# A change to a kernel

A Trainium2 kernel in raw Bass. Each change is traced through the code before it is run; then its result is given, and at the end why.

## The inputs

From the reference program:

~~~python
D_MODEL = 2048
BATCH = 1
SEQ = 512
DEPTH = 1
GRID_W = 64
CTX_LEN = 256
EPS = 1e-6
A_HEADS = 8
A_DK = 128
A_DV = 128
A_W = A_HEADS * A_DV
A_CONV = 5
A_CHUNK = 64
B_HEADS = 8
B_KV = 2
B_HD = 128
B_W = B_HEADS * B_HD
Q_BLOCK = 128
ROPE_THETA = 10000.0
CONV_CH = 2 * A_HEADS * A_DK + A_W
IN_COLS = 2 * A_HEADS * A_DK + 2 * A_W + 4 * A_HEADS + 2 * B_W + 2 * B_KV * B_HD + 2 * D_MODEL
kernel_name = 'hybrid_gdn_gqa_dit_block'
_drawn_inputs = setup_inputs
def setup_inputs(seed: int = 0) -> dict:
    key = jax.random.key(seed)
    ks = jax.random.split(key, 18)
    f32 = jnp.float32
    nrm = lambda k, shape, s: jax.random.normal(k, shape, f32) * s
    dt = jnp.exp(jax.random.uniform(ks[9], (DEPTH, 2, A_HEADS), f32,
                                    minval=float(np.log(1e-3)), maxval=float(np.log(1e-1))))
    return {
        'x': nrm(ks[0], (BATCH, SEQ, D_MODEL), 1.0),
        'c': nrm(ks[1], (BATCH, D_MODEL), 1.0),
        'ctx': nrm(ks[2], (BATCH, CTX_LEN, D_MODEL), 1.0),
        'c_ctx': nrm(ks[3], (D_MODEL,), 1.0),
        'w_mod': nrm(ks[4], (DEPTH, D_MODEL, 3 * D_MODEL), 0.5 * D_MODEL ** -0.5),
        'b_mod': nrm(ks[5], (DEPTH, 3 * D_MODEL), 0.01),
        'norm_w': 1.0 + nrm(ks[6], (DEPTH, D_MODEL), 0.02),
        'w_in': nrm(ks[7], (DEPTH, D_MODEL, IN_COLS), D_MODEL ** -0.5),
        'conv_w': nrm(ks[8], (DEPTH, A_CONV, CONV_CH), A_CONV ** -0.5),
        'a_log': jnp.log(jax.random.uniform(ks[10], (DEPTH, 2, A_HEADS), f32, minval=1.0, maxval=16.0)),
        'dt_bias': dt + jnp.log(-jnp.expm1(-dt)),
        'a_norm_w': 1.0 + nrm(ks[11], (DEPTH, A_DV), 0.02),
        'q_norm_w': 1.0 + nrm(ks[12], (DEPTH, B_HD), 0.02),
        'k_norm_w': 1.0 + nrm(ks[13], (DEPTH, B_HD), 0.02),
        'w_proj_a': nrm(ks[14], (DEPTH, A_W, D_MODEL), A_W ** -0.5),
        'w_proj_b': nrm(ks[15], (DEPTH, B_W, D_MODEL), B_W ** -0.5),
        'w_out': nrm(ks[16], (DEPTH, D_MODEL, D_MODEL), D_MODEL ** -0.5),
    }
def setup_inputs(seed=0):
    import zlib
    import numpy as np
    out = dict(_drawn_inputs(seed))
    spreads = {}
    factors = {'ctx': 5.595,
     'c_ctx': 4.62,
     'b_mod': 8.0,
     'norm_w': 8.0,
     'a_log': 2.847,
     'a_norm_w': 8.0,
     'q_norm_w': 8.0,
     'k_norm_w': 8.0}
    for name, (base, spread) in spreads.items():
        noise = np.random.default_rng([zlib.crc32(name.encode()), seed]).standard_normal(out[name].shape)
        drawn = base * np.exp(spread * noise) if base else spread * noise
        out[name] = __import__('jax').numpy.asarray(drawn.astype(out[name].dtype))
    for name, factor in factors.items():
        out[name] = (out[name] * factor).astype(out[name].dtype)
    return out
~~~

## The kernel

This version passes the check below. Parts that the changes do not touch are left out, as marked.

~~~python
from contextlib import ExitStack
import numpy as np
import concourse.bass as bass
from concourse import mybir
P = 128
DM = 2048
SEQ = 512
CTX = 256
TOK = SEQ + CTX
HEADS = 8
CONV = 5
KV = 2
HD = 128
KT = DM // P
LT = SEQ // P
CT = CTX // P
# ... lines 17 to 22 stand in the diff
COL_BQ, COL_BKV, COL_BZ, COL_BR = 4128, 5152, 5664, 6688
IDENT, LE, GE, GT, LT_, ONES, EYE32, NEG32 = 0, 128, 256, 384, 512, 640, 768, 800
SEL = NEG32 + 64
NCONST = SEL + 8
QUARTERS = 1.5 * 2 ** 21
def shape_constants():
    a = np.arange(P)
    t, i = a[:, None], a[None, :]
    parts = [t == i, t <= i, t >= i, t > i, t < i, np.ones((P, P), bool)]
    r, j = (a % 32)[:, None], np.arange(32)[None, :]
    parts.append(r == j)
    parts.append(-1.0 * (r > j))
    parts.append(-1.0 * (r < j))
    parts.append(t % 32 == np.arange(8)[None, :])
    consts = np.concatenate(parts, axis=1).astype(np.float32)
    assert consts.shape == (P, NCONST)
# ... lines 39 to 81 left out
        at = [n for n, p in enumerate(pieces) if p["g"] == gi]
# ... lines 83 to 87 left out
    at, end = {}, 0
# ... lines 89 to 126 left out
def build(nc, x, c, ctx, c_ctx, w_mod, b_mod, norm_w, w_in, conv_w, a_log, dt_bias, a_norm_w, q_norm_w,
# ... lines 128 to 130 left out
    GROUPS, PIECES = projection_plan()
    UNITS, PAIRS, AT_KK, KK_END, N_SLOTS = scan_plan()
    N_UNITS, N_LAT = len(UNITS), sum(u["lat"] for u in UNITS)
    NP = len(PIECES)
# ... lines 135 to 139 left out
    PAS = [gi for gi, g in enumerate(GROUPS) if g["kind"] == "pa"]
    G_BKV = G_AB + 1
    GATES = [gi for gi, g in enumerate(GROUPS) if g["kind"] == "gate"]
    BQS = [gi for gi, g in enumerate(GROUPS) if g["kind"] == "bq"]
    OUTS = [gi for gi, g in enumerate(GROUPS) if g["kind"] == "out"]
    N_GATE0 = GROUPS[GATES[0]]["first"]
    N_BQ0 = GROUPS[BQS[0]]["first"]
    N_PA0 = GROUPS[PAS[0]]["first"]
    N_MERGE0 = GROUPS[PAS[-1]]["last"] + 1
    N_OUT0 = GROUPS[OUTS[0]]["first"]
    N_FIN = N_GATE0 + 1 + -(-KK_END // 4)
    assert N_FIN + 15 <= N_BQ0, N_FIN - N_BQ0
    whole = [p["kind"] in ("mod", "ab") for p in PIECES]
    parts_made = np.cumsum([not w for w in whole]).tolist()
    SPLIT = [n for n in range(NP) if not whole[n]]
    mods_made = np.cumsum([p["kind"] == "mod" for p in PIECES]).tolist()
    MOD_AT = [n for n in range(NP) if PIECES[n]["kind"] == "mod"]
# ... lines 157 to 163 stand in the diff
    LOADS = []
    for n in range(NP):
        if n not in EARLY_AT and n != BRIDGE:
            LOADS.append(n)
        LOADS += [MOD_AT[m] + 1 for m in EARLY if n == MOD_AT[m - 8]]
        LOADS += [BRIDGE] * (n == MOD_AT[58])
    assert sorted(LOADS) == list(range(NP))
    RING_AT = [n for n in range(NP) if PIECES[n]["kind"] != "mod"]
    MODG = [dict(k0=2 * (q // 4), nk=2, col=2 * DM + 512 * (q % 4), width=512, kind="mod") for q in range(32)]
    MODG_AT = [N_FIN + r for r in (1, 2, 3, 4, *range(7, 11), *(11 + 2 * (i // 3) + (i % 3 == 2) for i in range(24)))]
    assert MODG_AT[-1] < GROUPS[BQS[0]]["last"]
    X_AT = [1 + 2 * t for t in range(NT)]
    COLS_AT = [g["last"] + 2 for g in MODS[:-1]] + [MODS[-1]["last"]]
    MODV_AT = [n + 1 for n in COLS_AT]
    H_AT = [max(MODV_AT[gi], X_AT[-1] + 6) for gi, g in enumerate(MODS) if g["scale"]]
# ... lines 179 to 190 stand in the diff
    def at(name, shape, off, dt=f32):
        return nc.alloc_sbuf_tensor_at(name, shape, dt, offset=base + off)
    consts = at("consts", [P, NCONST], A_CONST)
    beyond = [at(f"beyond{d}", [P, P], A_MASKS + 512 * d) for d in (0, 1)]
    small_top = [A_SMALL]
    def small(name, shape):
        n = int(np.prod(shape[1:])) * 4
        n = (n + 31) // 32 * 32
        t = at(name, shape, small_top[0])
        small_top[0] += n
        assert small_top[0] <= A_RING, small_top[0] - A_RING
        return t
    cols = small("cols", [P, 97])
    convw = small("convw", [P, 120])
    stat = small("stat", [P, 16])
    beta = small("beta", [P, NT * 16])
    betar = beta
    off_wrow = small_top[0]
    gdec = small("gdec", [P, NT * 16])
    crow = small("crow", [P, NT * 16])
    ngr = small("ngr", [P, NT * 16])
    off_dec = small_top[0]
    DEC = small("decays", [P, NT * 2, 3, 8])
    rk = small("rk", [P, 48])
    rq = small("rq", [P, 32])
    alog = small("alog", [P, 16])
    dtb = small("dt_bias_rows", [P, 16])
    sc2 = small("silu_c", [P, KT, 2])
    wrow = at("w_rows", [P, 256], off_wrow)
    ssq_o = at("ssq_o", [P, 32], off_dec)
# ... lines 221 to 229 stand in the diff
    raw_mod = [at(f"w_raw_mod{i}", [P, 1024], a) for i, a in enumerate(A_MODS)]
    RING_MOD = len(raw_mod)
    hc_hi = at("hc_hi", [P, KT, CTX], A_C, f32r)
    hc_lo = at("hc_lo", [P, KT, CTX], A_C + 16384, f32r)
    xnT = at("xnT", [P, KT, TOK], A_G)
    A_X = [A_G + 49152, A_G + 57344, A_H + 8192, A_H + 16384, A_H + 40960, A_H + 49152]
    xt = [at(f"x_rows{t}", [P, DM], a) for t, a in enumerate(A_X)]
    junk = at("junk", [P, DM], A_T)
    rows = at("rows", [97, P], A_T + 8192)
    crows = at("conv_rows", [120, P], A_T + 8704)
    modv = at("mod_vec", [P, 2, KT, 2], A_T + 9216)
    mrow = at("mod_rows", [P, 512], A_T + 9728)
    G_Q, G_K, G_V, G_O = A_G, A_G + 16384, A_G + 32768, A_G + 49152
    qT = at("qT", [P, HEADS, SEQ], G_Q)
    kTl = at("kT_latent", [P, HEADS, SEQ], G_K)
    vl = at("v_latent", [P, LT, 1024], G_V)
# ... lines 246 to 280 left out
    gsum_all = at("gate_sums", [P, DM], A_H + 22528)
    pa_gate = [at(f"pa_gates{i}", [P, 512], A_H + 53248 + 2048 * i) for i in range(2)]
    pa_out = [at(f"pa_stage{i}", [P, 512], A_H + 57344 + 2048 * i) for i in range(2)]
    sqj = at("square_out", [P, P], A_T + 12288)
    q_hi = at("att_q_hi", [P, HEADS, SEQ], A_H, f32r)
    q_lo = at("att_q_lo", [P, HEADS, SEQ], G_V + 16384, f32r)
    k_hi = at("att_k_hi", [P, KV, TOK], A_H + 16384, f32r)
    k_lo = [at(f"att_k_lo{kv}", [P, TOK], (A_H + 30720, A_MASKS)[kv], f32r) for kv in range(KV)]
    v_hl = at("att_v", [P, NT, 512], A_C + 16384, f32r)
    pt_hi = at("probsT_hi", [P, NT, SEQ], A_H + 34816, f32r)
    pt_lo_a = at("probsT_lo_a", [P, 4, SEQ], A_T, f32r)
    pt_lo_b = at("probsT_lo_b", [P, 2, SEQ], G_V + 12288, f32r)
    pt_lo_c = at("probsT_lo_c", [P, NT, SEQ], A_H, f32r)
    atmp = [at(f"a_tmp{i}", [P, 512], A_C + 2048 * i) for i in range(2)]
    probs = [at(f"probs{i}", [P, TOK], A_H + 47104 + 3072 * i) for i in range(2)]
# ... lines 296 to 298 left out
    btmp = at("b_tmp", [P, 512], A_H + 63488)
# ... lines 300 to 305 left out
    m_hi = at("m_hi", [P, KT, SEQ], A_H, f32r)
    m_lo = at("m_lo", [P, KT, SEQ], A_H + 32768, f32r)
# ... lines 308 to 321 left out
    with ExitStack() as stack:
        PS = stack.enter_context(nc.psum_tensor("psum", [P, 8 * 512], f32))
        sems = {}
        def S(name):
            if name not in sems:
                sems[name] = stack.enter_context(nc.semaphore(name))
            return sems[name]
        def bank(b, n=512, off=0):
# ... lines 330 to 340 left out
        def v_of(head, tile):
            t = vl[:, tile] if tile < LT else vc[:, tile - LT]
            return t[:, head * P:(head + 1) * P]
        HALF_BLOCKS = [[(64 * b + 32 * d, 64 * b + 32 * (1 - d)) for b in (0, 1)] for d in (0, 1)]
        def unit_col(d, tile, head):
            return tile * 16 + d * 8 + head
        def src_of(p):
            w = {"pa": w_proj_a, "merge": w_proj_b, "out": w_out, "mod": w_mod}.get(p["kind"], w_in)
            return w[0, p["k0"] * P:(p["k0"] + p["nk"]) * P, p["col"]:p["col"] + p["width"]].rearrange(
                "(t p) n -> p t n", p=P)
        def part(t, p):
            return t[:, 0:p["nk"] * p["width"]]
        def part3(t, p):
            return part(t, p).rearrange("p (t n) -> p t n", n=p["width"])
        def raw_of(n):
            if PIECES[n]["kind"] == "mod":
# ... lines 357 to 363 stand in the diff
                eng.wait_ge(S("mod_evac"), gi - 1)
            if g["kind"] == "conv" and gi - G_CONV0 >= 2:
                eng.wait_ge(S("conv_raw"), 2 * (gi - G_CONV0 - 1))
            if g["kind"] == "ab":
                eng.wait_ge(S("v_evac"), 8)
            if g["kind"] == "bkv":
                eng.wait_ge(S("conv_raw"), 24)
            if g["kind"] == "gate":
                k = GATES.index(gi)
                if k < 2:
                    eng.wait_ge(S("kv_evac"), 2 * k + 2)
                else:
                    eng.wait_ge(S("gate_evac"), 2 * (k - 1))
                if k >= GATES_FIRST:
                    eng.wait_ge(S("bq_evac"), LT)
            if g["kind"] == "bq":
# ... lines 380 to 405 left out
        def _(sp):
# ... lines 407 to 438 left out
            def scan_transfers(kk):
                for u in UNITS:
                    i = u["i"]
                    if kk == u["at"] + 2:
                        sp.wait_ge(S("k_rows"), i + 1)
                        sp.dma_start(kr_scr[i], KR[:].rearrange("p d u n -> p d (u n)")).then_inc(S("k_rows_out"), 16)
                    if kk == u["at"] + 4:
                        for d in (0, 1):
                            sp.wait_ge(S("L"), 2 * i + d + 1)
                        sp.dma_start(l_scr[i], LL[:].rearrange("p d u n -> p d (u n)")).then_inc(S("l_out"), 16)
                    if kk == u["at"] + 8:
                        sp.wait_ge(S("diagonal"), i + 1)
                        sp.dma_start(block_in[i].rearrange("e p j -> p e j"),
                                     DIAG[:].rearrange("p d u j -> p (d u) j")).then_inc(S("block_in"), 16)
                    if u["lat"] and kk == u["at"] + 6:
                        for d in (0, 1):
                            sp.wait_ge(S("scoresT"), 2 * u["li"] + d + 1)
                        sp.dma_start(at_scr[u["li"]], AT[:].rearrange("p d u n -> p d (u n)")).then_inc(
                            S("scores_out"), 16)
                if kk == PAIRS[0]["at"] - 9:
                    sp.wait_ge(S("diagonal"), N_UNITS)
                    sp.wait_ge(S("l_out"), 16 * N_UNITS)
                    load_L(0)
                    sp.wait_ge(S("k_rows_out"), 16 * N_UNITS)
                    load_k_rows(0)
                if kk == PAIRS[0]["at"] - 7:
                    sp.wait_ge(S("block_in"), 16 * N_UNITS)
                    load_unit(0)
                    sp.wait_ge(S("scores_out"), 16 * N_LAT)
                for p, pr in enumerate(PAIRS[:-1]):
                    after = PAIRS[p + 1]
                    if kk == pr["at_correct5"] + 1:
                        load_unit(p + 1)
                    if kk == pr["at_couple6"] + 1:
                        load_L(p + 1)
                    if after["lat"] and kk == pr["at_z"] + 2:
                        load_scores(p + 1)
                    if not after["last"] and kk == pr["at_z"] + 3:
                        load_k_rows(p + 1)
            sp.dma_start(consts[:], consts_in).then_inc(S("const_in"), 16)
            for n in LOADS:
                p = PIECES[n]
                if p["kind"] == "mod":
                    m = mods_made[n] - 1
# ... lines 483 to 489 stand in the diff
                    else:
                        sp.wait_ge(S("w_hi"), parts_made[before])
                        sp.wait_ge(S("w_lo"), parts_made[before])
# ... lines 493 to 499 stand in the diff
            for i in range(4):
                sp.wait_ge(S(f"out_dma{i}"), 16 * 3)
                sp.wait_ge(S(f"out_last{i}"), 16)
        @block.gpsimd
        def _(pool):
            pool.wait_ge(S("rows_in"), 80)
            for t in range(NT):
                if t >= 2:
                    pool.wait_ge(S(f"x_in{t % 2}"), 16 * (t // 2))
                src = x[0, t * P:(t + 1) * P, :] if t < LT else ctx[0, (t - LT) * P:(t - LT + 1) * P, :]
                pool.dma_start(xt[t][:], src).then_inc(S(f"x_in{t % 2}"), 16)
            pool.dma_start(alog[:], a_log[0].rearrange("d h -> (d h)").partition_broadcast(P)).then_inc(S("alog_in"), 16)
            pool.dma_start(dtb[:], dt_bias[0].rearrange("d h -> (d h)").partition_broadcast(P)).then_inc(S("alog_in"), 16)
            pool.wait_ge(S("h_lo"), 2 * KT)
            for i in range(2):
                pool.memset(rawc[i][:], 0.0).then_inc(S("zeroed"), 1)
            pool.wait_ge(S("prep"), 6)
            pool.dma_start(cum_scr, cumT[:]).then_inc(S("cum_out"), 16)
            pool.wait_ge(S("cum_out"), 16)
            pool.wait_ge(S("w_used"), N_GATE0)
# ... lines 520 to 609 left out
            def modg_load(q):
                if q >= 2:
                    pool.wait_ge(S("modg_used"), 2 * (q - 1))
                pool.dma_start(part3(raw_modg[q % 2], MODG[q]), src_of(MODG[q])).then_inc(S(f"modg_in{q % 2}"), 16)
# ... lines 614 to 645 left out
            pool.wait_ge(S("w_used"), N_PA0)
# ... lines 647 to 666 left out
                gates_load(m)
            for j in range(3):
                for t in range(LT):
                    pool.wait_ge(S("out_ready"), 4 * j + t + 1)
                    pool.dma_start(out[0, t * P:(t + 1) * P, 512 * j:512 * j + 512], ost[t][:]).then_inc(
                        S(f"out_dma{t}"), 16)
        @block.scalar
        def _(act):
            link = [0]
            def ln(ins):
                link[0] += 1
                ins.then_inc(S("act_chain"), 1)
                act.wait_ge(S("act_chain"), link[0])
            def hi_part(n):
                if n >= NP or whole[n]:
                    return
# ... lines 683 to 691 stand in the diff
                    act.wait_ge(S("x_ssq"), t)
                act.activation(junk[:], xt[t][:], ACT.Square, accum_out=stat[:, t:t + 1]).then_inc(S("x_ssq"), 1)
            def x_std(t):
                act.wait_ge(S("x_var"), t + 1)
                act.activation(stat[:, 8 + t:9 + t], stat[:, t:t + 1], ACT.Sqrt).then_inc(S("x_std"), 1)
            def x_columns(t):
                for q4 in range(4):
                    n = 4 * t + q4
                    act.wait_ge(S("xt_ready"), n + 1)
                    act.activation(xnT[:, 4 * q4:4 * q4 + 4, t * P:(t + 1) * P], bank4(n % 4), ACT.Copy).then_inc(
                        S("xt_evac"), 1)
            def h_hi_parts(j):
                for k in range(4 * j, 4 * j + 4):
                    act.wait_ge(S("h_ready"), k + 1)
                    act.activation(h_hi[:, k, :], xnT[:, k, 0:SEQ], ACT.Copy)
                    act.activation(hc_hi[:, k, :], xnT[:, k, SEQ:TOK], ACT.Copy).then_inc(S("h_hi"), 1)
            def conv_raw(ci):
                it = ITEMS[ci]
                g = CONVS[it["g"]]
                act.wait_ge(S("w_used"), g["last"] + 1)
# ... lines 712 to 716 left out
                lat = act.activation(rawc[ci % 2][:, 2:2 + SEQ], bank(b0 + it["j"]), ACT.Copy)
                if it["what"] == "q":
                    lat.then_inc(S("conv_raw"), 1)
                else:
                    act.activation(rawc[ci % 2][:, 518:774], bank(b0 + 2, 256, 256 * it["j"]), ACT.Copy).then_inc(
# ... lines 722 to 736 left out
            def prepare(slot):
                k, u = slot["kind"], UNITS[slot["item"]]
                i = u["i"]
                if k == "kt":
# ... lines 741 to 743 left out
                    for d in (0, 1):
                        for w in range(4):
                            h = 4 * u["half"] + w
                            ins = act.activation(KR[:, d, w, :], bank4(7)[:, w, :], ACT.Copy,
# ... lines 748 to 767 left out
            def diagonal_blocks(p):
                for d in (0, 1):
# ... lines 770 to 774 left out
                    for q in range(4):
                        act.activation(YY[d][32 * q:32 * q + 32, :, 32 * q:32 * q + 32], YC[d][32 * q:32 * q + 32],
                                       ACT.Copy)
                    for q in (2 * d, 2 * d + 1):
                        c = 32 * (q % 2)
                        ins = act.activation(X64[32 * q:32 * q + 32, :, c:c + 32], XC[d][32 * q:32 * q + 32], ACT.Copy)
                    ins.then_inc(S("diag"), 1)
            def scan(slot):
# ... lines 783 to 785 left out
                for d in (0, 1):
                    ps = bank4(4 + 2 * d + slot["i"] % 2)
                    done = S(f"gd{d}")
                    if k == "correct6":
                        act.wait_ge(S(f"gy{d}"), slot["pair"] + 1)
                        for u in range(4):
                            col = unit_col(d, pr["tiles"][d], 4 * pr["half"] + u)
                            ins = act.activation(YY[d][:, u, :], YY[d][:, u, :], ACT.Copy, scale=betar[:, col:col + 1])
                        ins.then_inc(done, 1)
                    elif k == "z":
                        act.wait_ge(S(f"gp{d}"), slot["i"] + 1)
                        act.activation(ZZ[d][:], ps, ACT.Copy).then_inc(done, 1)
            def bq_rows(j):
                act.wait_ge(S("w_used"), GROUPS[BQS[j]]["last"] + 1)
                act.wait_ge(S("a_lo"), HEADS)
                act.wait_ge(S("gsum_spill"), 64)
                for t in range(LT):
                    act.activation(bqr[:, t, 512 * j:512 * j + 512], bank(4 * j + t), ACT.Copy).then_inc(S("bq_evac"), 1)
            spills = [0]
            def gate_rows(n, j):
# ... lines 806 to 811 left out
                if j == 0:
                    act.wait_ge(S("w_used"), n)
# ... lines 814 to 841 left out
            for n in range(N_PA0):
                if n == N_GATE0:
                    act.wait_ge(S("conv_done"), 24)
                    act.wait_ge(S("prep"), 5)
                    for t in range(NT):
                        if t < NT - 1:
                            act.wait_ge(S("kv_rows_mm"), t + 1)
                        else:
                            act.wait_ge(S("w_used"), GROUPS[G_BKV]["last"] + 1)
                        act.activation(kvst[t][:], bank(t), ACT.Copy).then_inc(S("kv_evac"), 1)
                for m in range(NP):
                    if SPLIT_AT[m] == n:
                        hi_part(m)
# ... lines 855 to 861 left out
                for gi, g in enumerate(MODS):
                    if n == g["last"] + 1:
                        act.wait_ge(S("w_used"), n)
                        if gi:
                            act.wait_ge(S("mod_cols_mm"), gi)
                        act.activation(mrow[:], bank(6 + gi % 2), ACT.Copy).then_inc(S("mod_rows"), 1)
# ... lines 868 to 890 left out
                if 7 <= r < 11:
                    for h in (2 * (r - 7), 2 * (r - 7) + 1):
                        act.wait_ge(S("a_tmp"), h + 1)
                        act.activation(a_hi[:, h, :], atmp[h % 2][:], ACT.Copy).then_inc(S("a_hi"), 1)
# ... lines 895 to 907 left out
                if n == GROUPS[G_BKV]["first"] + 4:
                    act.wait_ge(S("w_used"), GROUPS[G_AB]["last"] + 1)
                    act.wait_ge(S("conv_done"), 24)
                    act.activation(ab_c[:, 0:SEQ], bank(6), ACT.Copy)
                    act.activation(ab_c[:, SEQ:TOK], bank(7, 256, 256), ACT.Copy).then_inc(S("ab_cols"), 1)
                if n == GROUPS[G_BKV]["first"] + 5:
# ... lines 914 to 917 left out
                    act.wait_ge(S("prep"), 1)
# ... lines 919 to 922 left out
                    act.wait_ge(S("prep"), 3)
# ... lines 924 to 930 left out
                if n == N_GATE0:
# ... lines 932 to 942 left out
            def q_columns(h, b):
                act.wait_ge(S("qt_ready"), h + 1)
                act.activation(q_hi[:, h, :], bank(b), ACT.Copy).then_inc(S("qt_evac"), 1)
            act.wait_ge(S("w_used"), N_PA0)
            act.wait_ge(S("kt_ready"), 2)
            act.activation(k_hi[:, 0, :], PS[:, 2048:2048 + TOK], ACT.Copy)
            act.activation(k_hi[:, 1, 512:TOK], bank(5, 256, 256), ACT.Copy).then_inc(S("kt_evac"), 1)
            q_columns(0, 6)
            act.activation(k_hi[:, 1, 0:512], bank(7), ACT.Copy).then_inc(S("kt_evac"), 1)
            gate_rows(N_PA0, 0)
            gate_rows(N_PA0, 1)
            def att_exp(i):
                act.wait_ge(S("negmax"), i + 1)
                if i >= 2:
                    act.wait_ge(S("pt_ready"), i - 1)
                act.activation(probs[i % 2][:], PS[:, (i % 2) * 1024:(i % 2) * 1024 + TOK], ACT.Exp,
                               bias=nmax[:, i:i + 1], scale=HD ** -0.5, accum_out=rsum[:, i:i + 1]).then_inc(
                    S("exp_done"), 1)
            att_exp(0)
# ... lines 962 to 968 stand in the diff
                    att_exp(i + 1)
                if qt == 0 and h >= 1:
                    act.wait_ge(S("pv_done"), h)
                act.wait_ge(S("pt_ready"), i + 1)
                act.activation(pt_hi[:, :, qt * P:(qt + 1) * P],
                               PS[:, 2048:2048 + TOK].rearrange("p (t n) -> p t n", t=NT), ACT.Copy).then_inc(
                    S("pt_evac"), 1)
                if i == 1:
                    act.activation(v_hl[:, :, 0:256], kvr[:, :, 256:512], ACT.Copy).then_inc(S("kt_evac"), 1)
# ... lines 978 to 989 stand in the diff
                        act.wait_ge(S("m_tmp"), m + 1)
                        act.activation(m_hi[:, m, :], mtmp[2 * (m % 2)][:], ACT.Copy).then_inc(S("m_hi"), 1)
        @block.vector
        def _(dve):
            link = [0]
            def ln(ins):
                link[0] += 1
                ins.then_inc(S("dve_chain"), 1)
                dve.wait_ge(S("dve_chain"), link[0])
            def lo_part(n):
                if n >= NP or whole[n]:
# ... lines 1001 to 1007 stand in the diff
            dve.wait_ge(S("const_in"), 16)
            for d, m in enumerate((GE, LE)):
                dve.tensor_scalar(beyond[d][:], consts[:, m:m + P], -1.0, -1e30, ALU.add, ALU.mult).then_inc(S("beyond"), 1)
            dve.wait_ge(S("rowsT"), 1)
            dve.tensor_copy(cols[:], bank(0, 97)).then_inc(S("cols"), 1)
            def x_var(t):
                dve.wait_ge(S("x_ssq"), t + 1)
                dve.tensor_scalar(stat[:, t:t + 1], stat[:, t:t + 1], 1.0 / DM, EPS, ALU.mult, ALU.add).then_inc(
                    S("x_var"), 1)
            def x_norm(t):
                dve.wait_ge(S("x_std"), t + 1)
                ln(dve.reciprocal(stat[:, 8 + t:9 + t], stat[:, 8 + t:9 + t]))
                dve.tensor_scalar(xt[t][:], xt[t][:], stat[:, 8 + t:9 + t], None, ALU.mult).then_inc(
                    S("xn"), 1)
            def mod_columns(gi):
# ... lines 1023 to 1184 left out
            def out_rows(j):
                if j < 3:
                    dve.wait_ge(S("w_used"), GROUPS[OUTS[j]]["last"] + 1)
# ... lines 1188 to 1266 left out
            def modg_sums(q):
# ... lines 1268 to 1270 left out
                a, w = gsum[q % 4], part3(raw_modg[q % 2], MODG[q])
# ... lines 1272 to 1278 left out
            for n in range(N_PA0):
                for m in range(NP):
                    if SPLIT_AT[m] == n:
                        lo_part(m)
# ... lines 1283 to 1336 left out
                if n == GROUPS[G_BKV]["first"] + 5:
# ... lines 1338 to 1345 left out
                    dve.tensor_tensor(ab_t[1][:], ab_t[0][:], ab_t[1][:], ALU.min).then_inc(S("prep"), 1)
# ... lines 1347 to 1362 left out
                    dve.tensor_tensor(ab_t[1][:], gdec[:], ab_t[0][:], ALU.subtract).then_inc(S("prep"), 1)
                    dve.wait_ge(S("item_pe"), 24)
                    ln(dve.tensor_scalar(rk[:], bank(7, 48), EPS, None, ALU.add))
                    dve.tensor_scalar(rq[:], bank(7, 32, 48), EPS, None, ALU.add).then_inc(S("prep"), 1)
# ... lines 1367 to 1374 left out
                if n == GROUPS[G_BKV]["first"] + 7:
                    dve.wait_ge(S("prep_mm"), 2)
                    dve.tensor_copy(gdec[:].rearrange("p (t d h) -> p t d h", d=2, h=8),
                                    bank(6, NT * 16, NT * 48).rearrange("p (t d h) -> p t d h", d=2, h=8)).then_inc(
                        S("prep"), 1)
                    dve.wait_ge(S("prep"), 4)
# ... lines 1381 to 1386 left out
                    dve.tensor_tensor(DEC[:, :, 1, :], DEC[:, :, 1, :], alpha[:].rearrange("p (a h) -> p a h", h=8),
                                      ALU.mult).then_inc(S("prep"), 1)
                    dve.wait_ge(S("prep_mm"), 3)
                    dve.tensor_copy(cumT[:], bank(7, P, 128)[0:NT * 16]).then_inc(S("prep"), 1)
# ... lines 1391 to 1409 left out
            def pa_gated(m):
                dve.wait_ge(S("w_used"), N_PA0 + m + 1)
# ... lines 1412 to 1435 left out
            dve.tensor_tensor(k_lo[1][:, 512:TOK], bank(5, 256, 256), k_hi[:, 1, 512:TOK].bitcast(f32),
                              ALU.subtract).then_inc(S("att_lo"), 1)
            att_max(0)
            for i in range(32):
                dve.wait_ge(S("exp_done"), i + 1)
                ln(dve.reciprocal(rsum[:, i:i + 1], rsum[:, i:i + 1]))
                dve.tensor_scalar(probs[i % 2][:], probs[i % 2][:], rsum[:, i:i + 1], None, ALU.mult).then_inc(
                    S("p_norm"), 1)
                if i:
                    pt_lo_part(i - 1)
                if i < 31:
                    att_max(i + 1)
                if i % 4 == 2 and i // 4 < 7:
                    q_lo_part(i // 4 + 1, 6)
                if i % 4 == 1 and i >= 5:
                    b_gated(i // 4 - 1)
# ... lines 1452 to 1458 stand in the diff
                    dve.wait_ge(S("kt_evac"), 3)
# ... lines 1460 to 1471 stand in the diff
                        dve.tensor_copy(grow[:, 512 * q:512 * q + 512], bank(4 + q)).then_inc(S("grow_evac"), 1)
                e = n - N_MERGE0
                if e >= 2 and e % 2 == 0 and e // 2 <= 8:
                    j = e // 2 - 1
                    for m in (2 * j, 2 * j + 1):
                        dve.wait_ge(S("w_used"), n)
                        dve.wait_ge(S(f"gates_in{m % 4}"), 32 * (m // 4 + 1))
                        if m >= 2:
                            dve.wait_ge(S("m_lo"), m - 1)
                        t0, t1 = mtmp[2 * (m % 2)], mtmp[2 * (m % 2) + 1]
                        dve.tensor_tensor(t1[:], bank(2 * (j % 4) + m % 2), gsig[m % 4][:, 1, :], ALU.mult).then_inc(
                            S("m_psum"), 1)
                        dve.wait_ge(S("m_psum"), m + 1)
                        dve.tensor_tensor(t0[:], gsig[m % 4][:, 0, :], t1[:], ALU.add).then_inc(S("m_tmp"), 1)
                    for m in (2 * j, 2 * j + 1):
                        dve.wait_ge(S("m_hi"), m + 1)
# ... lines 1488 to 1493 left out
        def _(pe):
# ... lines 1495 to 1622 left out
                            ins = pe.matmul(ps[:, u, :], YY[d][:, u, :], RR[d][:, u, :], start=True, stop=True)
                        elif k == "qs":
                            ins = pe.matmul(ps[:, u, :], qT[:, h, tile * P:(tile + 1) * P], SS[:, d, h, :], start=True, stop=True)
                        elif k == "az":
                            ins = pe.matmul(ps[:, u, :], AT[:, d, u, :], ZZ[d][:, u, :], start=True, stop=True)
                        elif k == "kz":
                            ins = pe.matmul(ps[:, u, :], KR[:, d, u, :], ZZ[d][:, u, :], start=True, stop=True)
                    ins.then_inc(S(f"gp{d}"), 1)
            def piece(n, halves=(0, 1), ks=None):
                p = PIECES[n]
                gi = p["g"]
                g = GROUPS[gi]
                first, last = n == g["first"], n == g["last"]
                ins = None
                kind = p["kind"]
                if kind == "pa":
# ... lines 1639 to 1645 stand in the diff
                    if 1 in halves:
                        ins.then_inc(S("w_used"), 1)
                    return
                if first and (not ks or ks[0] == 0):
                    accs_free_needed(pe, gi)
                if whole[n]:
                    place, loaded, count = raw_of(n)
                    pe.wait_ge(loaded, count)
                    if kind == "ab":
                        for dst, parts in ((bank(6), (h_hi, h_lo)), (bank(7, 256, 256), (hc_hi, hc_lo))):
                            for k0 in range(0, KT, 4):
                                for v, h_ in enumerate(parts):
                                    for q in range(4):
                                        ins = pe.matmul(dst[32 * q:32 * q + 32], part3(place, p)[:, k0 + q, :],
                                                        h_[:, k0 + q, :].bitcast(f32), start=k0 == 0 and v == 0,
                                                        stop=k0 == KT - 4 and v == 1)
                        ins.then_inc(S("w_used"), 1)
                        return
                    b0 = 6 + gi % 2
                    if first and gi < 2:
                        pe.wait_ge(S("rows_zero"), gi + 1)
                    for kk in range(p["nk"]):
                        k = p["k0"] + kk
                        c0 = 32 * (k % 4)
                        ins = pe.matmul(bank(b0)[c0:c0 + 2], sc2[:, k, :], part3(place, p)[:, kk, :],
                                        start=k < 4, stop=k >= KT - 4)
                    ins.then_inc(S("w_used"), 1)
# ... lines 1673 to 1679 stand in the diff
                            k = p["k0"] + kk
                            if t < LT:
                                l = (h_hi[:, k, t * P:(t + 1) * P], h_lo[:, k, t * P:(t + 1) * P])
                            else:
                                l = (hc_hi[:, k, (t - LT) * P:(t - LT + 1) * P], hc_lo[:, k, (t - LT) * P:(t - LT + 1) * P])
                            ins = three(bank(t), l, (wh[:, kk, :], wl[:, kk, :]), False, kk == p["nk"] - 1)
                        ins.then_inc(S("kv_rows_mm") if t < NT - 1 else S("w_used"), 1)
                    return
                if gi == BQS[0] and first:
                    for pair in ((0, 1), (2, 3)):
                        if pair[0]:
                            pe.wait_ge(S("gate_evac"), 2 * GATES_FIRST)
                        for kk in range(p["nk"]):
                            k = p["k0"] + kk
                            for t in pair:
                                ins = three(bank(t), (h_hi[:, k, t * P:(t + 1) * P], h_lo[:, k, t * P:(t + 1) * P]),
                                            (wh[:, kk, :], wl[:, kk, :]), kk == 0, False)
                    ins.then_inc(S("w_used"), 1)
                    return
                if n == NP - 1:
                    b0 = 4 * (g["j"] % 2)
                    for t in range(LT):
                        for kk in range(p["nk"]):
                            k = p["k0"] + kk
                            ins = three(bank(b0 + t), (m_hi[:, k, t * P:(t + 1) * P], m_lo[:, k, t * P:(t + 1) * P]),
                                        (wh[:, kk, :], wl[:, kk, :]), False, kk == p["nk"] - 1)
                        ins.then_inc(S("last_rows"), 1)
                    return
                for kk in ks or range(p["nk"]):
# ... lines 1709 to 1714 left out
                    if kind in ("conv", "gate", "merge"):
                        src = (h_hi, h_lo)
                        b0 = 3 * ((gi - G_CONV0) % 2)
                        if kind == "gate":
                            b0 = 2 * (GATES.index(gi) % 2)
                        if kind == "merge":
                            src = (b_hi, b_lo)
                            b0 = 2 * (g["j"] % 4)
                            if g["j"] == 0:
                                pe.wait_ge(S("b_lo"), k + 1)
                        for j in (0, 1):
                            w = (wh[:, kk, j * P:(j + 1) * P], wl[:, kk, j * P:(j + 1) * P])
                            ins = three(bank(b0 + j), w, (src[0][:, k, :], src[1][:, k, :]), st, sp_)
                        if kind == "conv" and g["what"] != "q":
                            for j in (0, 1):
                                w = (wh[:, kk, j * P:(j + 1) * P], wl[:, kk, j * P:(j + 1) * P])
                                ins = three(bank(b0 + 2, 256, 256 * j), w, (hc_hi[:, k, :], hc_lo[:, k, :]),
                                            st and j == 0, sp_, shared=True)
                        if kind == "gate":
                            if kk == p["nk"] - 1:
                                ins.then_inc(S("w_used"), 1)
                            if n == N_GATE0 + 1 and kk == 0:
                                pe.wait_ge(S("prep"), 5)
                                pe.wait_ge(S("kv_evac"), NT)
                            for s in slots_at(n, kk):
                                if "item" in s:
                                    prepare(s)
                                else:
                                    scan(s)
                    elif kind in ("bkv", "bq", "out"):
                        b0 = {"out": 4 * (g.get("j", 0) % 2), "bq": 4 * g.get("half", 0)}.get(kind, 0)
                        for t in range(NT if kind == "bkv" else LT):
                            if kind == "out":
                                l = (m_hi[:, k, t * P:(t + 1) * P], m_lo[:, k, t * P:(t + 1) * P])
                            elif t < LT:
                                l = (h_hi[:, k, t * P:(t + 1) * P], h_lo[:, k, t * P:(t + 1) * P])
                            else:
                                l = (hc_hi[:, k, (t - LT) * P:(t - LT + 1) * P], hc_lo[:, k, (t - LT) * P:(t - LT + 1) * P])
                            ins = three(bank(b0 + t), l, (wh[:, kk, :], wl[:, kk, :]), st, sp_)
                if kind != "gate" and kk == p["nk"] - 1:
                    ins.then_inc(S("w_used"), 1)
            def q_transposes(h, b):
# ... lines 1757 to 1768 left out
            for n in range(N_PA0):
                if n == N_PA0 - 1:
# ... lines 1771 to 1808 left out
                if n == GROUPS[G_BKV]["first"] + 6:
                    pe.wait_ge(S("prep"), 2)
# ... lines 1811 to 1820 left out
                if n == GROUPS[G_BKV]["first"] + 7:
                    pe.wait_ge(S("prep"), 4)
                    pe.transpose(bank(7, P, 128)[0:NT * 16], gdec[:], ident).then_inc(S("prep_mm"), 1)
            def scores(i):
# ... lines 1825 to 1833 left out
                q = tuple(part[:, h, qt * P:(qt + 1) * P] for part in (q_hi, q_lo))
# ... lines 1835 to 1850 left out
            for i in range(32):
                h, qt = divmod(i, 4)
                half_first = i == 0 or qt == 3
                if half_first:
                    piece(N_PA0 + i // 2, (i % 2,))
# ... lines 1856 to 1863 left out
                if not half_first:
                    piece(N_PA0 + i // 2, (i % 2,))
# ... lines 1866 to 1872 left out
                ins.then_inc(S("pt_ready"), 1)
            piece(N_MERGE0)
            values(HEADS - 1)
            for n in range(N_MERGE0, NP):
                if n > N_MERGE0:
                    piece(n)
                if n == N_MERGE0 + 1:
                    pe.wait_ge(S("pt_lo"), 32)
                    pe.wait_ge(S("b_tmp"), HEADS)
                    pe.wait_ge(S("pa_mul"), 16)
                    pe.wait_ge(S("gsum_in"), 16)
                    for q in range(4):
                        pe.matmul(bank(4 + q), ones, gsum_all[:, 512 * q:512 * q + 512], start=True, stop=True).then_inc(
                            S("grow_mm"), 1)
INPUTS = ["x", "c", "ctx", "c_ctx", "w_mod", "b_mod", "norm_w", "w_in", "conv_w", "a_log", "dt_bias", "a_norm_w",
          "q_norm_w", "k_norm_w", "w_proj_a", "w_proj_b", "w_out"]
# ... lines 1889 to 1895 stand in the diff
    out = nc.dram_tensor("out_dram", (1, SEQ, DM), mybir.dt.float32, kind="ExternalOutput").ap()
    build(nc, *args, out)
    return run_bass_kernel_spmd(nc, [arrays], core_ids=[0]).results[0]["out_dram"]
~~~

## The check

Each version is built for the chip and then run in the instruction-level simulator with its race detector on. The run must end, and the outputs must be finite and agree with the reference within bounds. A version can fail by a data race, a semaphore race, a deadlock, NaN or inf, wrong values, a read of memory that it has not written, or a refusal by the build. The simulator fills memory that was never written with NaN and refuses most reads of bytes that still belong to an earlier tile.

## Change 1, to the kernel above

~~~diff
--- before.py
+++ after.py
@@ -17,6 +17,7 @@
 NT = LT + CT
 EPS = 1e-6
 GRID_W = 64
+SPLITS = 3
 ROPE_THETA = 10000.0
 COL_AQ, COL_AK, COL_AV, COL_AZ = 0, 1024, 2048, 3072
 COL_AB = 4096
@@ -157,7 +158,7 @@
     EARLY_AT = [MOD_AT[m] + 1 for m in EARLY]
     BRIDGE = MOD_AT[63] + 1
     BEFORE_LAST = {MOD_AT[63]: (BRIDGE, 0)} | {MOD_AT[m - 6 + 2 * kk]: (MOD_AT[m] + 1, kk) for m in EARLY for kk in range(3)}
-    SPLIT_AT = [n - 1 for n in range(NP)]
+    SPLIT_AT = [n - 2 if n > MOD_AT[-1] + 3 else n - 1 for n in range(NP)]
     for m in EARLY:
         SPLIT_AT[MOD_AT[m] + 1] = MOD_AT[m - 8]
     SPLIT_AT[BRIDGE] = MOD_AT[59]
@@ -179,12 +180,12 @@
     H_PARTS_AT = [a + 1 for a in H_AT[:-1]] + [H_AT[-1]]
     def slots_at(n, q):
         return AT_KK.get(4 * (n - N_GATE0 - 1) + q, []) if N_GATE0 < n < N_BQ0 else []
-    base = 16512
+    base = 4224
     A_CONST, A_SMALL, A_RING = 0, 6688, 11104
     A_MASKS = 4 * NCONST
     A_X64 = A_MASKS + 1024
     assert A_X64 + 1024 <= A_SMALL
-    A_H = A_RING + 24576
+    A_H = A_RING + 12288 * SPLITS
     A_C = A_H + 65536
     A_G = A_C + 32768
     A_T = A_G + 65536
@@ -221,9 +222,9 @@
     ssq_a = at("ssq_a", [P, 44], off_dec + 128)
     nmax = at("neg_max", [P, 32], off_dec + 320)
     rsum = at("row_sum", [P, 32], off_dec + 448)
-    raw = [at(f"w_raw{i}", [P, 1024], A_RING + 4096 * i) for i in range(2)]
-    whi = [at(f"w_hi{i}", [P, 1024], A_RING + 8192 + 4096 * i, f32r) for i in range(2)]
-    wlo = [at(f"w_lo{i}", [P, 1024], A_RING + 16384 + 4096 * i, f32r) for i in range(2)]
+    raw = [at(f"w_raw{i}", [P, 1024], A_RING + 4096 * i) for i in range(SPLITS)]
+    whi = [at(f"w_hi{i}", [P, 1024], A_RING + 4096 * (SPLITS + i), f32r) for i in range(SPLITS)]
+    wlo = [at(f"w_lo{i}", [P, 1024], A_RING + 4096 * (2 * SPLITS + i), f32r) for i in range(SPLITS)]
     h_hi = at("h_hi", [P, KT, SEQ], A_H, f32r)
     h_lo = at("h_lo", [P, KT, SEQ], A_H + 32768, f32r)
     A_MODS = [A_H + 24576, A_H + 28672, A_H + 57344, A_H + 61440, A_C + 12288, A_C + 28672]
@@ -357,7 +358,7 @@
                 m = mods_made[n] - 1
                 return raw_mod[m % RING_MOD], S(f"w_in_mod{m % RING_MOD}"), 16 * (m // RING_MOD + 1)
             r = n - mods_made[n]
-            return raw[r % 2], S(f"w_in{r % 2}"), 16 * (r // 2 + 1)
+            return raw[r % SPLITS], S(f"w_in{r % SPLITS}"), 16 * (r // SPLITS + 1)
         def accs_free_needed(eng, gi):
             g = GROUPS[gi]
             if g["kind"] == "mod" and gi >= 2:
@@ -483,7 +484,7 @@
                     before = MOD_AT[m - RING_MOD] if m >= RING_MOD else None
                 else:
                     r = n - mods_made[n]
-                    before = RING_AT[r - 2] if r >= 2 else None
+                    before = RING_AT[r - SPLITS] if r >= SPLITS else None
                 if before is not None:
                     if whole[before]:
                         sp.wait_ge(S("w_used"), before + 1)
@@ -493,7 +494,7 @@
                 place, loaded, _ = raw_of(n)
                 sp.dma_start(part3(place, p), src_of(p)).then_inc(loaded, 16)
                 for q in range(4):
-                    scan_transfers(4 * (n - 3 - N_GATE0 - 1) + q)
+                    scan_transfers(4 * (n - 4 - N_GATE0 - 1) + q)
             for t in range(LT):
                 sp.wait_ge(S("out_ready"), 12 + t + 1)
                 sp.dma_start(out[0, t * P:(t + 1) * P, 1536:2048], ost[t][:]).then_inc(S(f"out_last{t}"), 16)
@@ -683,9 +684,9 @@
                 p, i = PIECES[n], parts_made[n] - 1
                 place, loaded, count = raw_of(n)
                 act.wait_ge(loaded, count)
-                if i >= 2:
-                    act.wait_ge(S("w_used"), SPLIT[i - 2] + 1)
-                act.activation(part(whi[i % 2], p), part(place, p), ACT.Copy).then_inc(S("w_hi"), 1)
+                if i >= SPLITS:
+                    act.wait_ge(S("w_used"), SPLIT[i - SPLITS] + 1)
+                act.activation(part(whi[i % SPLITS], p), part(place, p), ACT.Copy).then_inc(S("w_hi"), 1)
             def x_square(t):
                 act.wait_ge(S(f"x_in{t % 2}"), 16 * (t // 2 + 1))
                 if t > 0:
@@ -962,7 +963,7 @@
             for i in range(32):
                 h, qt = divmod(i, 4)
                 if i % 2 == 0:
-                    hi_part(N_PA0 + i // 2 + 1)
+                    hi_part(N_PA0 + i // 2 + 2)
                 if qt == 2 and h < 7:
                     q_columns(h + 1, 6)
                 if i < 31:
@@ -978,12 +979,12 @@
                 if qt == 1 and h >= 1:
                     act.wait_ge(S("b_tmp"), h)
                     act.activation(b_hi[:, h - 1, :], btmp[:], ACT.Copy).then_inc(S("b_hi"), 1)
-            hi_part(N_MERGE0 + 1)
+            hi_part(N_MERGE0 + 2)
             act.wait_ge(S("b_tmp"), HEADS)
             act.activation(b_hi[:, HEADS - 1, :], btmp[:], ACT.Copy).then_inc(S("b_hi"), 1)
             for n in range(N_MERGE0, NP):
                 if n > N_MERGE0:
-                    hi_part(n + 1)
+                    hi_part(n + 2)
                 j = n - N_MERGE0 - 2
                 if j >= 0 and j % 2 == 0 and j // 2 < 8:
                     for m in (j, j + 1):
@@ -1001,7 +1002,7 @@
                     return
                 p, i = PIECES[n], parts_made[n] - 1
                 dve.wait_ge(S("w_hi"), i + 1)
-                dve.tensor_tensor(part(wlo[i % 2], p), part(raw_of(n)[0], p), part(whi[i % 2], p).bitcast(f32),
+                dve.tensor_tensor(part(wlo[i % SPLITS], p), part(raw_of(n)[0], p), part(whi[i % SPLITS], p).bitcast(f32),
                                   ALU.subtract).then_inc(S("w_lo"), 1)
             for b in (6, 7):
                 dve.memset(bank(b), 0.0).then_inc(S("rows_zero"), 1)
@@ -1452,7 +1453,7 @@
                 if i % 2:
                     pa_gated(i // 2)
                 else:
-                    lo_part(N_PA0 + i // 2 + 1)
+                    lo_part(N_PA0 + i // 2 + 2)
                 if i % 4 == 1 and i >= 5:
                     b_lo_part(i // 4 - 1)
                 if i == 2:
@@ -1460,12 +1461,12 @@
                     dve.tensor_tensor(v_hl[:, :, 256:512], kvr[:, :, 256:512], v_hl[:, :, 0:256].bitcast(f32),
                                       ALU.subtract).then_inc(S("att_lo"), 1)
             pt_lo_part(31)
-            lo_part(N_MERGE0 + 1)
+            lo_part(N_MERGE0 + 2)
             b_gated(HEADS - 1)
             b_lo_part(HEADS - 1)
             for n in range(N_MERGE0, NP):
                 if n > N_MERGE0:
-                    lo_part(n + 1)
+                    lo_part(n + 2)
                 if n == N_MERGE0 + 2:
                     for q in range(4):
                         dve.wait_ge(S("grow_mm"), q + 1)
@@ -1639,7 +1640,7 @@
                     if 0 in halves:
                         accs_free_needed(pe, gi)
                         pe.wait_ge(S("w_lo"), parts_made[n])
-                    wh, wl = (part3(w[(parts_made[n] - 1) % 2], p) for w in (whi, wlo))
+                    wh, wl = (part3(w[(parts_made[n] - 1) % SPLITS], p) for w in (whi, wlo))
                     for half in halves:
                         for kk in range(4 * half, 4 * half + 4):
                             ins = three(bank(7), (wh[:, kk, :], wl[:, kk, :]), (a_hi[:, kk, :], a_lo[:, kk, :]), kk == 0, kk == 7)
@@ -1673,7 +1674,7 @@
                     return
                 i = parts_made[n] - 1
                 pe.wait_ge(S("w_lo"), i + 1)
-                wh, wl = part3(whi[i % 2], p), part3(wlo[i % 2], p)
+                wh, wl = part3(whi[i % SPLITS], p), part3(wlo[i % SPLITS], p)
                 if kind == "bkv" and last:
                     for t in range(NT):
                         for kk in range(p["nk"]):
@@ -1889,7 +1890,7 @@
 def kernel(**inputs):
     import concourse.bacc as bacc
     from concourse.bass_utils import run_bass_kernel_spmd
-    nc = bacc.Bacc("TRN2", target_bir_lowering=False, num_devices=1)
+    nc = bacc.Bacc("TRN2", target_bir_lowering=False, num_devices=1, dynamic_dma_scratch_size=4096)
     arrays = {f"{name}_dram": np.ascontiguousarray(inputs[name]) for name in INPUTS}
     arrays["consts_dram"], arrays["rope_dram"] = shape_constants()
     args = [nc.dram_tensor(name, a.shape, mybir.dt.float32, kind="ExternalInput").ap() for name, a in arrays.items()]
~~~

### Trace

1. Hunks in order.
- `SPLITS = 3` is a new constant.
- `SPLIT_AT` becomes n-2 for n > MOD_AT[-1]+3.
- `base` goes from 16512 to 4224, and `A_H` becomes A_RING + 36864.
- `raw`, `whi` and `wlo` get three buffers each.
- `raw_of` uses r%3, semaphores `w_in0..2` and count 16*(r//3+1).
- The SP reuse wait looks at RING_AT[r-3], and `scan_transfers` lags by 4 pieces instead of 3.
- `hi_part` waits for SPLIT[i-3], and `lo_part` and both PE readers index modulo 3.
- The attention and merge loops split one piece further ahead (+2) on ACT and DVE.
- The Bacc constructor gets `dynamic_dma_scratch_size=4096`.

2. Space. The old A_H was at 16512+11104+24576 = 52192. The new one is at 4224+11104+36864 = 52192. Everything derived from A_H (A_C, A_G, A_T) keeps its address, so the top does not move. The small area and constants move down by 12288 together. The old base is 16384+128 and the new one is 4096+128, so if the scratch has the size passed and sits at the bottom, the base clears it by the same 128 bytes.

3. Ring layout. `raw` covers A_RING+0..12288, `whi` 12288..24576 and `wlo` 24576..36864, which ends exactly at A_H. `small` asserts `small_top[0] <= A_RING`. No printed buffer other than these is placed at A_RING. Each holds [P,1024] fp32 = 4096 bytes, which matches the step.

4. Is any raw buffer overwritten while still read? Loads r=0,1,2 need no wait. Load r=3 writes raw[0] and waits `w_hi` and `w_lo` at parts_made[RING_AT[0]], so both readers of raw[0] have finished. The waits are on engine-attached increments, which the Trainium skill's PSUM page treats as completion signals. A middle case: r-3 is the "ab" piece, where `whole[before]` selects `w_used >= before+1`, i.e. PE finished with that raw buffer. The index r counts ab while i does not; raw uses r everywhere through `raw_of`, and whi/wlo use i everywhere in the printed lines.

5. Semaphore counts for the loads. r=0 fills w_in0 to 16, r=3 to 32. The r=3 DMA is issued only after w_lo of r=0, itself after the count 16 was seen. So two DMAs never share one of these semaphores in flight, which the skill's DMA page warns about.

6. Is whi/wlo overwritten while PE reads? `hi_part` of part i waits `w_used >= SPLIT[i-3]+1`, the last PE use of slot i%3. `lo_part` waits `w_hi >= i+1`, which carries that order on to wlo. Early pieces have ks parts run before their own place, but `w_used` is incremented only when kk == nk-1, so partial use does not release the slot. SPLIT[i-3] is a non-mod, non-ab piece, and PE completes in issue order, so the count identifies it.

7. Are splits issued in order of i? With M = MOD_AT[-1]: BRIDGE = M+1 at MOD_AT[59], M+2 at M+1, M+3 at M+2, M+4 at M+2, M+5 at M+3. Iteration M+2 takes two, in ascending m. Thus w_hi and w_lo still count parts in order.

8. Could a split ahead of time deadlock? In iteration k, ACT does `hi_part(k+2)`, waiting `w_used >= (k-1)+1 = k`. Before, it did `hi_part(k+1)` with SPLIT[i-2] = k-1, again `w_used >= k`. The same wait stands at the same place. At M+2, `hi_part(M+4)` needs BRIDGE done, `w_used >= M+2`, as `hi_part(M+3)` did before.

9. Around ab (index a): iteration a+1 does `hi_part(a+3)`. Load a+3 has before = a and waits `w_used >= a+1`. Previously iteration a+1 did `hi_part(a+2)`, whose load waited for the same count. The w_used bound is SPLIT[i-3] = a-1, lower still. Iteration a-2 would split a itself, but `whole[n]` returns. Closed with equal or weaker waits.

10. SP order with scan transfers. Load k+2 is now queued behind transfers for piece k-3; formerly load k+1 was behind transfers for 4*(k+0-3-...), also piece k-3. So iteration k waits on the same transfers. In the other direction, transfers of piece m follow load m+4, which waits w_lo(m+1), split in iteration m-1; formerly load m+3 waited w_lo(m+1), split in iteration m. The requirement became earlier. Every n up to NP-1 still calls `scan_transfers`, and N_FIN+15 <= N_BQ0 leaves many later loads, so no transfer is dropped by the shift of one piece.

11. The handoff at N_PA0. The main loop covers SPLIT_AT < N_PA0, so n <= N_PA0+1. Loop i=0 takes N_PA0+2; i=2 takes +3; i=30 takes +17 = N_MERGE0+1. Then N_MERGE0+2, then n=N_MERGE0+1 takes N_MERGE0+3, and so on to NP-1; for n=NP-2 and NP-1 the guard `n >= NP` returns. DVE takes the identical list. Nothing is skipped or doubled.

12. Waits there: at i=2t, `hi_part(N_PA0+t+2)` waits `w_used >= N_PA0+t`, reached by PE at i=2t-1 in half 1. The former wait was the same count. `hi_part(N_MERGE0+2)` waits w_used N_MERGE0, before the b_hi work; formerly SPLIT[i-2] for N_MERGE0+1 gave the same. The final piece increments `last_rows`, not w_used, but no split waits beyond NP-4's count.

13. Does the smaller scratch starve the Pool DMAs? The skill places SWDGE descriptor rings in this carveout and lists too many descriptors as a hang cause. An x load has 128 rows; `modg_load` is [128,2,512], 256 runs, or 16 per engine plus completion. At 16 bytes, 4096 bytes holds 256 per ring partition. The printed Pool DMAs have long runs. Other Pool transfers are in left-out lines 520-609 and 614-666 and cannot be checked.

14. Leftover modulo 2 uses: the printed readers of whi, wlo and raw are all changed; lines 1709-1714 and 1771-1808 are left out.

15. Weighing: no fault follows from the printed code. The riskiest access is ACT's early write of whi[i%3], closed by `act.wait_ge(S("w_used"), SPLIT[i - SPLITS] + 1)`. The remaining risk is the 4096-byte scratch against unseen Pool DMAs. The forecast is that the version passes.

Verdict before the run: it passes the check (chance of passing: 85 in 100).

### Result

The version failed with a data race.

~~~text
PsumBankConflict: PSUM bank conflict (core 0): PE WRITE(psum) and the earlier DVE READ(psum) both use PSUM bank 7, partitions 0-31, and nothing orders them: the earlier instruction is DVE instruction #325 and engine PE is only synchronized with DVE instructions through #324.
Prior Instruction I-5189 : DVE TensorCopy wait:S[prep_mm]>=3 out=[dt.float32@cumT_146_set:[[128, 96], [1, 128]]] in=[dt.float32@psum_set+3712:[[4096, 96], [1, 128]]]  update:S[prep]++1
Current Instruction I-10682 :  PE Matmult wait:S[kv_evac]>=6 out=[dt.float32@psum_set+3584:[[4096, 128], [1, 128]]] in=[dt.float32@consts_49_set:[[872, 128], [1, 128]], dt.float32@kT_context_104_set:[[2048, 128], [1, 128]]] start_tensor_calc=True stop_tensor_calc=True is_transpose=True tile_size=(128, 128) tile_position=(0, 0) 
~~~

## Trying a fix

PE's transpose of `kT_context` into PSUM bank 7 is unordered after DVE #325, the `cumT` copy that reads that bank. DVE's increments of `prep` put `DEC` at 5 and `cumT` at 6, but PE waits only for 5, hence "through #324". Formerly `lo_part(N_GATE0 + 1)` ran in iteration N_GATE0, after `cumT`, so PE's `w_lo` wait hid the short count. The new `n - 2` in `SPLIT_AT` moves it to the start of iteration N_GATE0-1, likely bkv's `first + 7`, before `cumT`. PE must wait for 6. Likewise `lo_part(n + 2)` now splits merge piece N_MERGE0+4 before the `grow_evac` copies of banks 4 to 7, and that piece writes banks 4 and 5. Any guard in `accs_free_needed` is unprinted, so an explicit wait belongs there.

~~~diff
--- before.py
+++ after.py
@@ -1724,4 +1724,6 @@
                             if g["j"] == 0:
                                 pe.wait_ge(S("b_lo"), k + 1)
+                            if g["j"] == 2:
+                                pe.wait_ge(S("grow_evac"), 4)
                         for j in (0, 1):
                             w = (wh[:, kk, j * P:(j + 1) * P], wl[:, kk, j * P:(j + 1) * P])
@@ -1736,5 +1738,5 @@
                                 ins.then_inc(S("w_used"), 1)
                             if n == N_GATE0 + 1 and kk == 0:
-                                pe.wait_ge(S("prep"), 5)
+                                pe.wait_ge(S("prep"), 6)
                                 pe.wait_ge(S("kv_evac"), NT)
                             for s in slots_at(n, kk):
~~~

Count 6 includes the `cumT` read, and its `prep_mm` 3 comes from an earlier PE transpose, so no cycle arises. The four `grow_evac` increments need only `grow_mm`, issued after piece N_MERGE0+1, and a split whose `w_used` count is already due; that wait closes too, and is redundant if a left-out line has it. No space changes. The remaining risk is another unprinted order that rested on the later splits, or the smaller DMA scratch. Passing is likely. Chance of passing: 77 in 100.

The patched version passed the check.

The pass confirms that the patch orders piece N_GATE0+1's slots after the `cumT` copy; nothing was run on a chip. The `prep` wait cures the reported race. The `grow_evac` wait guesses at the left-out `accs_free_needed` lines: no report named banks 4 and 5, so it is unproven and may add needless order. Change 1 stays whole.

## Why change 1 failed

A PE wait orders only the DVE work at or before the increment it counts. The code's own count for `prep` was short in the passing kernel too; the `w_lo` wait at the head of piece N_GATE0+1 protected bank 7 there by the accident of where the split stood. The Trainium skill's PSUM page says a TensorE write and a VectorE read of one bank and quadrant at once raise `PSUM_COLLISION` and can give wrong data.

The trace in hindsight. Step 8 is true but too narrow: "The same wait stands at the same place" compares what `hi_part` waits for, and the step only asked about deadlock. Step 6 likewise looked only at the reuse of the ring. No step asked what else PE's `w_lo` wait had ordered: every DVE instruction issued before that `lo_part`.

The printed code pointed to it, though that iteration N_GATE0-1 is bkv's `first + 7` rests on the left-out piece plan. The loop `if SPLIT_AT[m] == n:` with `lo_part(m)` stands above the `first + 7` block, and Pool's `pool.wait_ge(S("prep"), 6)` before storing `cumT` gives the count that PE's wait lacked. Step 15 is the false step: it says that no fault follows from the printed code, and forecasts a pass. It named the `whi` write as the riskiest access, but bank 7 was the exposed one. Step 13's sentence that the printed Pool DMAs have long runs is false for the `alog` and `dtb` loads, whose runs are 16 floats, but the run did not turn on it. Step 13's worry about the scratch gave no fault: the patched version keeps the smaller scratch and passed the simulator.

To carry over. When a change moves a semaphore-raising instruction earlier on its engine, list the instructions it now precedes, and for each one check that every conflicting access on another engine is still ordered after it, by a wait that counts its own increment or, for a compute instruction, that of a later compute instruction or drain of its engine, directly or through a third engine.
